# Forward pass of a three-layer recurrent, attention and mixture-of-experts network

A Trainium2 kernel in Tile, and a series of changes to it. Each change is traced through the code, then its result is given.

The kernel runs three layers on 512 tokens and ends in a mixture of 16 experts, in `moe`. For each expert, `gather` fetches up to 128 token rows into `xg`, TensorE transposes them, and `block` runs the gate, up and down matmuls on weights that `piece` splits into a high and a low part. `rest` handles further groups of 128 rows inside nested `tc.If` blocks, with unsplit weights read directly from `rg` and `rd`, and `scatter` writes each result to `yd`. Weights arrive by DMA into two slots each of `rg` and `rd`, one expert ahead. Semaphores come from the tracked accesses to each tile, and a slot passes to its tag's next tile only after every access to the old one; a `tc.If` is scheduled as one unit.

## The inputs

The reference program's inputs, by name, type and shape:

~~~text
x: float32 [1, 512, 1024]
mem: float32 [1, 256, 1024]
norm_mix_pre: float32 [2, 1024]
norm_mix_post: float32 [2, 1024]
norm_ffn_pre: float32 [2, 1024]
norm_ffn_post: float32 [2, 1024]
mem_norm: float32 [1024]
w_mem_kv: float32 [2, 1024, 512]
w_in_a: float32 [1, 1024, 1792]
conv_w: float32 [1, 4, 768]
conv_b: float32 [1, 768]
w_gate_r: float32 [1, 6, 128, 128]
b_gate_r: float32 [1, 768]
w_gate_i: float32 [1, 6, 128, 128]
b_gate_i: float32 [1, 768]
lru_lambda: float32 [1, 768]
norm_kv: float32 [1024]
w_kv_shared: float32 [1024, 512]
w_in_b: float32 [1, 1024, 1024]
sinks: float32 [1, 12]
w_out: float32 [2, 1024, 1024]
w_ffn_in: float32 [2, 1024, 5632]
w_ffn_out: float32 [2, 2816, 1024]
c_2: float32 [1, 1024]
ctx_2: float32 [1, 256, 1024]
c_ctx_2: float32 [1024]
w_ada_2: float32 [1, 1024, 6144]
b_ada_2: float32 [1, 6144]
g_pre_mix_2: float32 [1, 1024]
g_post_mix_2: float32 [1, 1024]
g_pre_ffn_2: float32 [1, 1024]
g_post_ffn_2: float32 [1, 1024]
w_in_2: float32 [1, 1024, 1536]
conv_w_2: float32 [1, 3, 512]
conv_b_2: float32 [1, 512]
w_q_2: float32 [1, 128, 4, 4]
w_k_2: float32 [1, 128, 4, 4]
w_v_2: float32 [1, 128, 4, 4]
w_if_fwd_2: float32 [1, 1536, 8]
b_if_fwd_2: float32 [1, 8]
w_if_bwd_2: float32 [1, 1536, 8]
b_if_bwd_2: float32 [1, 8]
mlstm_norm_w_2: float32 [1, 512]
mlstm_skip_2: float32 [1, 512]
w_fourier_2: float32 [1, 4, 128, 128]
w_out_2: float32 [1, 1024, 1024]
w_router_group_2: float32 [1, 1024, 4]
b_router_group_2: float32 [1, 4]
w_router_expert_2: float32 [1, 1024, 16]
b_router_expert_2: float32 [1, 16]
w_gate_2: float32 [1, 16, 1024, 512]
w_up_2: float32 [1, 16, 1024, 512]
w_down_2: float32 [1, 16, 512, 1024]
~~~

## The kernel

This version passes the check below. Parts that the changes do not touch are left out, as marked.

~~~python
import math
import numpy as np
import concourse.bass as bass
import concourse.tile as tile
from concourse import mybir
F32 = mybir.dt.float32
F32R = mybir.dt.float32r
I32 = mybir.dt.int32
AF = mybir.ActivationFunctionType
ALU = mybir.AluOpType
AX = mybir.AxisListType
PSUM = bass.MemoryType.PSUM
DRAM = bass.MemoryType.DRAM
P = 128
T = 512
D = 1024
NM = 256
DFF = 2816
EPS = 1e-6
NEG = -1e30
FFN_PARTS = [(0, 8), (8, 7), (15, 7)]
HEAD_ORDER = [0, 3, 1, 4, 2, 5, 6, 9, 7, 10, 8, 11]
Q_PERM = np.concatenate([np.arange(h * 64, h * 64 + 64) for h in HEAD_ORDER])
def _cols(v):
    return np.ascontiguousarray(v.reshape(-1, P).T)
def _feat(x):
    n = x.shape[0]
    return np.ascontiguousarray(x.T.reshape(-1, P, n).transpose(1, 0, 2))
def _wchunks(w, width=256):
    k, m = w.shape
    return np.ascontiguousarray(w.reshape(k // P, P, m // width, width).transpose(2, 1, 0, 3))
VEC = {}
CST = {}
CS1 = {}
CS2 = {}
NE = 16
ORDER_F = [0, 1, 2, 3, 4, 5]
ORDER_B = [1, 0, 5, 4, 3, 2]
def _pack(parts, table):
    at = 0
    out = []
    for name, a in parts:
        table[name] = (at, a.shape[1])
        at += a.shape[1]
        out.append(a)
    return np.ascontiguousarray(np.concatenate(out, 1))
def _consts():
# ... lines 48 to 52 left out
    C = np.ones((P, T), f)
    S = np.zeros((P, T), f)
# ... lines 55 to 77 left out
    def blk(x):
        return x.reshape(4, P, T).transpose(1, 0, 2).reshape(P, 4 * T).astype(f)
# ... lines 80 to 92 left out
def _consts3():
    f = np.float32
    m = np.arange(P)
    lt = (m[:, None] < m[None, :]).astype(f)
    io = np.broadcast_to(np.arange(4, dtype=f), (P, 4))
    eb = np.broadcast_to((np.arange(NE) * T).astype(f), (P, NE))
    return np.ascontiguousarray(np.concatenate([lt, io, eb], 1))
def _sincos():
    f = np.float32
    q = D // 4
    freq = (f(1.0) / (f(10000.0) ** (np.arange(q, dtype=f) / f(q)))).astype(f)
    rows, cols = T // 64, 64
    r = np.arange(rows, dtype=f)[:, None] * freq
    c = np.arange(cols, dtype=f)[:, None] * freq
    er = np.concatenate([np.sin(r), np.cos(r)], -1)
    ec = np.concatenate([np.sin(c), np.cos(c)], -1)
    emb = np.concatenate([np.broadcast_to(er[:, None], (rows, cols, D // 2)),
                          np.broadcast_to(ec[None], (rows, cols, D // 2))], -1)
    return emb.reshape(T, D).astype(f)
def _bdiag(w):
    out = np.zeros((4, P, P), w.dtype)
    w = w.reshape(4, 32, 4, 4)
    for b in range(32):
        out[:, 4 * b:4 * b + 4, 4 * b:4 * b + 4] = w[:, b]
    return np.ascontiguousarray(out.transpose(1, 0, 2))
def prep(i):
# ... lines 119 to 188 left out
    a["b_rt"] = np.ascontiguousarray(np.concatenate([i["b_router_group_2"][0], i["b_router_expert_2"][0]])[None])
    g = i["w_gate_2"][0].reshape(NE, 8, P, T)
    u = i["w_up_2"][0].reshape(NE, 8, P, T)
    a["w_gu"] = np.ascontiguousarray(np.concatenate([g, u], 3).transpose(0, 2, 1, 3))
    a["w_dn"] = np.ascontiguousarray(i["w_down_2"][0].reshape(NE, 4, P, D).transpose(0, 2, 1, 3))
    tab = D + np.arange(NE * T, dtype=np.int32)
    a["tab0"] = np.ascontiguousarray(tab.reshape(NE * T, 1))
    a["dest"] = np.ascontiguousarray(
        (np.arange(T, dtype=np.int32).reshape(4, P).T[:, :, None] * 2 + np.arange(2, dtype=np.int32)).reshape(P, 8))
    return a
class Kern:
    def __init__(self, tc, I, O, tap=None):
        self.tc, self.nc, self.I, self.O = tc, tc.nc, I, O
        self.tapf = tap
        self.fake = None
    def tap(self, name, ap):
        if self.tapf and name in self.O:
            self.nc.sync.dma_start(self.O[name], ap)
    def v(self, name):
        s, n = VEC[name]
        return self.vec[:, s:s + n]
    def c(self, name):
        if name in CST:
            s, n = CST[name]
            return self.cst[:, s:s + n]
        s, n = CS1[name]
        return self.cst1[:, s:s + n]
    def X1(self, shape, dt=F32):
        return self.px.tile([P, *shape], dt, name="X1")
    def split(self, hi, lo, src, scale=None):
        nc = self.nc
        if scale is None:
            ins = nc.scalar.copy(hi, src)
            nc.vector.tensor_sub(lo, src, hi.bitcast(F32))
            return ins
        else:
            nc.scalar.activation(hi, src, AF.Copy, scale=scale)
            nc.vector.scalar_tensor_tensor(lo, src, scale, hi.bitcast(F32), op0=ALU.mult, op1=ALU.subtract)
    def mm3(self, ps, wh, wl, xh, xl, start, stop):
        mm = self.nc.tensor.matmul
        mm(ps, lhsT=wh, rhs=xh, start=start, stop=False)
        mm(ps, lhsT=wh, rhs=xl, start=False, stop=False)
        mm(ps, lhsT=wl, rhs=xh, start=False, stop=stop)
    def wload(self, src, K, gain=None):
        nc = self.nc
        raw = self.pw.tile([P, K, 256], F32, name="wraw", bufs=self.rawb)
        nc.sync.dma_start(raw, src)
        out = []
        for k0 in range(0, K, 4):
            n = min(4, K - k0)
            hi = self.pw.tile([P, 4, 256], F32R, name="whi", bufs=self.wbufs)
            lo = self.pw.tile([P, 4, 256], F32R, name="wlo", bufs=self.wbufs)
            if gain is None:
                self.split(hi[:, :n], lo[:, :n], raw[:, k0:k0 + n])
            else:
                for k in range(n):
                    self.split(hi[:, k], lo[:, k], raw[:, k0 + k], gain[:, k0 + k:k0 + k + 1])
            out.append((hi, lo))
        return out
    def dense(self, chunks, K, xh, xl, N, evac, first=4, gain=None, order=None):
        M = len(chunks) * 2
# ... lines 250 to 253 left out
        while i < M:
# ... lines 255 to 258 left out
            for m in grp:
                if m // 2 not in loaded:
                    loaded[m // 2] = self.wload(chunks[m // 2], K, gain)
                ps.append(self.pps.tile([P, T], F32, name="mm", bufs=6))
            for k in range(K):
                for m, p in zip(grp, ps):
                    hi, lo = loaded[m // 2][k // 4]
                    o = (m % 2) * P
                    self.mm3(p[:, :N], hi[:, k % 4, o:o + P], lo[:, k % 4, o:o + P], xh[:, k, :N], xl[:, k, :N],
                             k == 0, k == K - 1)
            for m, p in zip(grp, ps):
                evac(m, p[:, :N])
    def rsqrt(self, y, x, w):
        nc = self.nc
        t = self.pt.tile([P, w], I32, name="rs_t", bufs=2)
        a = self.pt.tile([P, w], F32, name="rs_a", bufs=2)
        nc.vector.tensor_scalar(t, x.bitcast(I32), 1, None, op0=ALU.logical_shift_right)
        nc.vector.tensor_scalar(y.bitcast(I32), t, -1.0, 1597463007.0, op0=ALU.mult, op1=ALU.add)
        for _ in range(3):
            nc.vector.tensor_mul(a, y, y)
            nc.vector.scalar_tensor_tensor(a, a, -0.5, x, op0=ALU.mult, op1=ALU.mult)
            nc.vector.scalar_tensor_tensor(y, a, 1.5, y, op0=ALU.add, op1=ALU.mult)
    def rstd_row(self, accs, N, out, dim=D):
        nc = self.nc
        nt = N // P
        ps = self.pps.tile([P, T], F32, name="ax", bufs=2)
# ... lines 285 to 288 left out
        x = self.pt.tile([P, 4], F32, name="rs_x", bufs=2)
        y = self.pt.tile([P, 4], F32, name="rs_y", bufs=2)
        nc.vector.tensor_scalar(x[:, :nt], ps[:, :nt], 1.0 / dim, EPS, op0=ALU.mult, op1=ALU.add)
        self.rsqrt(y[:, :nt], x[:, :nt], nt)
        dg = self.pt.tile([P, 4, P], F32, name="tmp", bufs=self.tb)
        nc.vector.tensor_mul(dg[:, :nt], self.c("ident")[:, None, :].to_broadcast([P, nt, P]),
                             y[:, :nt, None].to_broadcast([P, nt, P]))
        ps2 = self.pps.tile([P, T], F32, name="ax", bufs=2)
        nc.tensor.matmul(ps2[:, :N], lhsT=self.ones, rhs=dg[:, :nt].rearrange("p a b -> p (a b)"), start=True, stop=True)
        nc.scalar.copy(out, ps2[:, :N])
    def tmp(self, n=T):
        t = self.pt.tile([P, T], F32, name="tmp", bufs=self.tb)
        return t[:, :n]
    def sq_acc(self, acc, src, first):
        nc = self.nc
        if first:
            nc.scalar.activation(acc, src, AF.Square)
        else:
            s = self.tmp(acc.shape[-1])
            nc.scalar.activation(s, src, AF.Square)
            nc.gpsimd.tensor_add(acc, acc, s)
    def acc_tile(self, n=T):
        t = self.pt.tile([P, T], F32, name="acc", bufs=2)
        return t[:, :n]
    def row_tile(self, n=T):
        t = self.pt.tile([P, T], F32, name="rrow", bufs=2)
        return t[:, :n]
    def post_norm(self, mix, acc, gain, h, next_gain, last=None):
# ... lines 317 to 320 left out
        if last is None:
            xh = self.p1.tile([P, 8, T], F32R, name="xh")
            xl = self.p1.tile([P, 8, T], F32R, name="xl")
        acc2 = self.acc_tile() if last is None else last
        for c in range(8):
            t = self.tmp()
            nc.vector.scalar_tensor_tensor(t, mix[:, c], gain[:, c:c + 1], rr, op0=ALU.mult, op1=ALU.mult)
            (nc.gpsimd if c % 2 else nc.vector).tensor_add(h[:, c], h[:, c], t)
            if last is None:
                self.split(xh[:, c], xl[:, c], h[:, c], None if next_gain is None else next_gain[:, c:c + 1])
            self.sq_acc(acc2, h[:, c], c == 0)
        if last is not None:
            return acc2
        rr2 = self.row_tile()
        self.rstd_row([acc2], T, rr2)
        return xh, xl, rr2
    def out_proj(self, chunks, yh, yl):
        mix = self.X1([8, T])
        acc = self.acc_tile()
        def evac(m, ps):
            self.sq_acc(acc, ps, m == 0)
            self.nc.vector.tensor_copy(mix[:, m], ps)
        self.dense(chunks, 8, yh, yl, T, evac)
        return mix, acc
    def ffn(self, l, xh, xl, rr):
# ... lines 346 to 349 left out
        for p, (s, n) in enumerate(FFN_PARTS):
            ah = self.p1.tile([P, 8, T], F32R, name="ah")
            al = self.p1.tile([P, 8, T], F32R, name="al")
            gt = {}
            def evac(m, ps):
                j = m // 2
                t = self.tmp()
                if m % 2 == 0:
                    nc.vector.tensor_mul(t, ps, rr)
                    nc.scalar.activation(t, t, AF.Silu)
                    gt[j] = t
                else:
                    nc.vector.tensor_mul(t, ps, rr)
                    (nc.gpsimd if j % 2 else nc.vector).tensor_mul(t, t, gt.pop(j))
                    self.split(ah[:, j], al[:, j], t)
            self.dense([self.I[f"w_fi{l}"][s + j] for j in range(n)], 8, xh, xl, T, evac, first=first)
            for _ in range(4):
# ... lines 367 to 369 left out
            def evac2(m, ps):
                if p == 0:
                    nc.vector.tensor_copy(mix[:, m], ps)
                else:
                    nc.vector.tensor_add(mix[:, m], mix[:, m], ps)
                if last:
                    self.sq_acc(acc, mix[:, m], m == 0)
            self.dense([self.I[f"w_fo{l}_{p}"][j] for j in range(4)], n, ah, al, T, evac2, first=2)
        return mix, acc
    def mem_kv(self):
# ... lines 380 to 382 left out
        mh = self.p1.tile([P, 8, NM], F32R, name="ah")
        ml = self.p1.tile([P, 8, NM], F32R, name="al")
        acc = self.acc_tile(NM)
        for c in range(8):
            self.split(mh[:, c], ml[:, c], mt[:, c], self.v("mem_norm")[:, c:c + 1])
            self.sq_acc(acc, mt[:, c], c == 0)
        rr = self.row_tile(NM)
        self.rstd_row([acc], NM, rr)
        self.mk, self.mv = [], []
        for l in range(2):
            mk = self.p1.tile([P, 2, NM], F32, name=f"mk{l}")
            mv = self.p1.tile([P, 2, 256], F32, name=f"mv{l}")
            self.mk.append(mk)
            self.mv.append(mv)
            def evac(m, ps):
                if m < 2:
                    nc.vector.tensor_mul(mk[:, m], ps, rr)
                    return
                t = self.tmp(NM)
                nc.vector.tensor_mul(t, ps, rr)
                pt = self.pps.tile([P, T], F32, name="ax", bufs=2)
                for b in range(2):
                    nc.tensor.transpose(pt[:, b * P:(b + 1) * P], t[:, b * P:(b + 1) * P], self.c("ident"))
                nc.scalar.copy(mv[:, :, (m - 2) * P:(m - 1) * P], pt[:, :256].rearrange("p (b f) -> p b f", b=2))
            self.dense([self.I[f"w_mem{l}"][j] for j in range(2)], 8, mh, ml, NM, evac)
    def pv_evac(self, pls, yh, yl, c):
        for r, ps in enumerate(pls):
            s = slice(64 * r, 64 * r + 64)
            self.nc.scalar.copy(yh[s, c], ps[s])
            self.nc.vector.tensor_sub(yl[s, c], ps[s], yh[s, c].bitcast(F32))
    def mem_attn(self, l, mq, yh, yl):
        nc = self.nc
        mk, mv = self.mk[l], self.mv[l]
        for c in range(2):
            pts = [self.p1.tile([P, 2, T], F32, name="pT", bufs=2) for _ in range(2)]
            for tp in range(2):
                pss = [self.pps.tile([P, 2, NM], F32, name="mm", bufs=6) for _ in range(2)]
# ... lines 420 to 424 left out
                for r in range(2):
                    ps = pss[r]
                    st = self.pt.tile([P, 3, 2], F32, name="at_s", bufs=3)
                    nc.vector.reduce_max(st[:, 0], ps, axis=AX.X)
                    nc.vector.tensor_scalar(st[:, 0], st[:, 0], -0.125, None, op0=ALU.mult)
                    e = self.pt.tile([P, 2, NM], F32, name="tmp", bufs=self.tb)
# ... lines 431 to 434 left out
                    px = self.pps.tile([P, 2, 2, P], F32, name="ax", bufs=2)
# ... lines 436 to 441 left out
            for r in range(2):
                ps = self.pps.tile([P, T], F32, name="mm", bufs=6)
# ... lines 444 to 447 left out
    def log_sigmoid_cols(self, out, x, n):
        nc = self.nc
        t = self.p1.tile([P, 4, n], F32, name="ls")
# ... lines 451 to 463 left out
    def layer_a(self, h):
        nc = self.nc
        I = self.I
        xh = self.p1.tile([P, 8, T], F32R, name="xh")
        xl = self.p1.tile([P, 8, T], F32R, name="xl")
# ... lines 469 to 475 left out
        kv = self.p1.tile([P, 4, T], F32, name="kv")
        wg = kv[:, :3].rearrange("p a (b c) -> p (a b) c", b=4).rearrange("p (a j) c -> p a j c", j=2)
        nc.sync.dma_start(wg, I["w_gate"])
        lam = self.p1.tile([P, 3, 6], F32, name="lam")
# ... lines 480 to 482 left out
        hb = self.p1.tile([P, 2, 6], F32, name="hb")
# ... lines 484 to 487 left out
        sc = self.p1.tile([P, 8, T], F32, name="ah")
        av, vv, zv = {}, {}, {}
        mq = hs[:, 6:8]
        def lru1(c):
# ... lines 492 to 499 left out
            pr = [self.pps.tile([P, T], F32, name="ax", bufs=2) for _ in range(2)]
# ... lines 501 to 514 left out
        def lru2(c):
            z, v, a = zv[c], vv[c], av[c]
            nc.scalar.activation(z, z, AF.Sqrt)
            nc.vector.memset(z[:, 0:1], 1.0)
            nc.vector.scalar_tensor_tensor(v, v, 0.5, z, op0=ALU.mult, op1=ALU.mult)
            nc.vector.tensor_tensor_scan(hs[:, c], a, v, 0.0, op0=ALU.mult, op1=ALU.add)
        xrs = {}
        st = {}
        def evac(m, ps):
# ... lines 524 to 531 left out
            elif m < 8:
                nc.vector.tensor_mul(mq[:, m - 6], ps, rr)
                if m == 7:
                    st["yh"] = self.p1.tile([P, 8, T], F32R, name="ah")
                    st["yl"] = self.p1.tile([P, 8, T], F32R, name="al")
# ... lines 537 to 553 left out
    def rope(self, out, src):
        nc = self.nc
        ps = self.pps.tile([P, T], F32, name="ax", bufs=2)
        nc.tensor.matmul(ps, lhsT=self.c("perm"), rhs=src, start=True, stop=True)
        t = self.tmp()
        nc.vector.tensor_mul(t, ps, self.c("ropes"))
        nc.gpsimd.tensor_mul(out, src, self.c("ropec"))
        nc.gpsimd.tensor_add(out, out, t)
    def layer_b(self, h, xh, xl, rr, acc2):
        nc = self.nc
        I = self.I
        kv = self.p1.tile([P, 4, T], F32, name="kv")
        kT = kv[:, :2]
        vt = kv[:, 2:].rearrange("p a (b c) -> p (a b) c", b=2)
        sk = self.p1.tile([P, 12], F32, name="sk")
        nc.sync.dma_start(sk, I["sinks"].to_broadcast([P, 12]))
        def evac_kv(m, ps):
            t = self.tmp()
            nc.vector.tensor_mul(t, ps, rr)
            if m < 2:
                self.rope(kT[:, m], t)
                return
            pt = self.pps.tile([P, 4, P], F32, name="ax", bufs=2)
            for b in range(4):
                nc.tensor.transpose(pt[:, b], t[:, b * P:(b + 1) * P], self.c("ident"))
            nc.scalar.copy(vt[:, :, (m - 2) * P:(m - 1) * P], pt)
        self.dense([I["w_kv"][j] for j in range(2)], 8, xh, xl, T, evac_kv, gain=self.v("norm_kv"))
        qm = self.X1([8, T])
        yh = self.p1.tile([P, 8, T], F32R, name="ah")
        yl = self.p1.tile([P, 8, T], F32R, name="al")
        def swa(c):
            kc = c // 3
            pls = [self.pps.tile([P, T], F32, name="mm", bufs=6) for _ in range(2)]
            skc = sk[:, 2 * c:2 * c + 2]
            for np_ in range(2):
                pss = [self.pps.tile([P, 2, 256], F32, name="mm", bufs=6) for _ in range(2)]
# ... lines 590 to 596 left out
                for r in range(2):
                    ps = pss[r]
                    e = self.pt.tile([P, 2, 256], F32, name="tmp", bufs=self.tb)
                    st = self.pt.tile([P, 5, 2], F32, name="sw_s", bufs=3)
# ... lines 601 to 615 left out
                    px = self.pps.tile([P, 2, 2, P], F32, name="ax", bufs=2)
                    pT = self.pt.tile([P, 2, 2, P], F32, name="tmp", bufs=self.tb)
# ... lines 618 to 634 left out
        def evac_q(m, ps):
            if m >= 6:
                nc.vector.tensor_mul(qm[:, m], ps, rr)
                if m == 7:
                    self.mem_attn(1, qm[:, 6:8], yh, yl)
                return
            t = self.tmp()
            nc.vector.tensor_mul(t, ps, rr)
            self.rope(qm[:, m], t)
            swa(m)
# ... lines 645 to 650 left out
        for f in range(2):
            po = self.p1.tile([P, 4, T], F32, name="kv")
# ... lines 653 to 657 left out
    def c2(self, name):
        s, n = CS2[name]
        return self.cst2[:, s:s + n]
    def ada_start(self):
        nc = self.nc
        self.sc = self.pt.tile([P, 2, 8], F32, name="silc")
        for j, n in enumerate(("c", "c_ctx")):
            nc.scalar.activation(self.sc[:, j], self.v(n), AF.Silu)
        self.ada_next = 0
    def ada_step(self):
# ... lines 668 to 672 left out
        raw = self.pw.tile([P, 8, 256], F32, name="wraw", bufs=self.rawb)
        nc.sync.dma_start(raw, self.I["w_ada"][j])
        for w in range(2 if j < 8 else 1):
# ... lines 676 to 682 left out
            ps = self.pps.tile([P, T], F32, name="ax", bufs=2)
# ... lines 684 to 688 left out
            else:
                r, o = divmod((j - 8) * 256, D)
                ro = self.pt.tile([1, 3, 256], F32, name="rowt", bufs=1)
# ... lines 692 to 700 left out
    def conv3(self, out, x, n, st):
        nc = self.nc
        for c in range(4):
            y = self.tmp(n)
            nc.scalar.activation(y, x[:, c], AF.Identity, bias=self.v("conv_b_2")[:, c:c + 1],
                                 scale=self.v("conv2_w1")[:, c:c + 1])
            nc.vector.scalar_tensor_tensor(y[:, 1:], x[:, c, :n - 1], self.v("conv2_w0")[:, c:c + 1], y[:, 1:],
                                           op0=ALU.mult, op1=ALU.add)
            nc.vector.scalar_tensor_tensor(y[:, :n - 1], x[:, c, 1:], self.v("conv2_w2")[:, c:c + 1], y[:, :n - 1],
                                           op0=ALU.mult, op1=ALU.add)
            nc.scalar.activation(out[:, c], y, AF.Silu)
    def features(self, xm, act, n, q, k, v, G, c0):
        nc = self.nc
        for w, (src, dst) in enumerate(((act, q), (act, k), (xm, v))):
            for c in range(4):
                ps = self.pps.tile([P, T], F32, name="mm", bufs=6)
                nc.tensor.matmul(ps[:, :n], lhsT=self.wqkv[:, w, c], rhs=src[:, c], start=True, stop=True)
                nc.scalar.copy(dst[:, c], ps[:, :n])
        ps = self.pps.tile([P, T], F32, name="ax", bufs=2)
# ... lines 720 to 727 left out
        for t in range(n // P):
            for src, dst in ((k, self.ktok), (v, self.vext)):
                px = self.pps.tile([P, 4, P], F32, name="mm", bufs=6)
# ... lines 731 to 733 left out
    def mix_in(self, h, acc):
        nc, tc, I = self.nc, self.tc, self.I
        gs = self.pm.tile([P, 2, 8], F32, name="gs")
        for w in range(2):
            nc.vector.scalar_tensor_tensor(gs[:, w], self.modc[:, w, 8:16], 1.0, self.v("g_pre_mix_2"),
                                           op0=ALU.add, op1=ALU.mult)
        def modulate(dh, dl, src, w, n, rr):
            for c in range(8):
                t = self.tmp(n)
                sh = self.modc[:, w, c:c + 1]
                nc.vector.scalar_tensor_tensor(t, src[:, c], gs[:, w, c:c + 1], rr, op0=ALU.mult, op1=ALU.mult)
                nc.scalar.activation(dh[:, c], t, AF.Identity, bias=sh)
                nc.vector.scalar_tensor_tensor(dl[:, c], t, sh, dh[:, c].bitcast(F32), op0=ALU.add, op1=ALU.subtract)
        with tc.tile_pool(name="pa", bufs=1) as pa, tc.tile_pool(name="pw2", bufs=1) as pw:
            self.pw = pw
            self.wqkv = pa.tile([P, 3, 4, P], F32, name="wqkv")
            nc.sync.dma_start(self.wqkv, I["w_qkv"])
            self.wif = pa.tile([P, 12, P], F32, name="wif")
            nc.sync.dma_start(self.wif, I["w_if"])
            wfo = self.pt.tile([P, 4, P], F32, name="tmp", bufs=self.tb)
            nc.sync.dma_start(wfo, I["w_four"])
            dftc = pa.tile([P, 2, P], F32, name="dftc")
            nc.sync.dma_start(dftc, I["dftc"])
            ab = pa.tile([P, 4, 2, P], F32, name="ab")
            for j in range(2):
                ps = self.pps.tile([P, 4, P], F32, name="mm", bufs=6)
                nc.tensor.matmul(ps, lhsT=dftc[:, j], rhs=wfo, start=True, stop=True)
                nc.scalar.copy(ab[:, :, j], ps)
            NC = 256
# ... lines 763 to 765 left out
            qkv = self.pm.tile([P, 3, 4, NC], F32, name="X2")
            c3 = self.pm.tile([P, 2, 8, NC], F32R, name="X3")
# ... lines 768 to 781 left out
            xl = self.pm.tile([P, 8, T], F32R, name="X2")
            modulate(xh, xl, h, 0, T, rr)
            xu = self.pm.tile([P, 2, 4, T], F32, name="X4")
            xm, u = xu[:, 0], xu[:, 1]
            def evac(m, ps):
                if m < 4:
                    nc.vector.tensor_copy(xm[:, m], ps)
                    if m == 3:
                        self.conv3(self.act, xm, T, None)
                elif m < 8:
                    nc.scalar.activation(self.sz[:, m - 4], ps, AF.Silu)
                else:
                    nc.vector.tensor_copy(u[:, m - 8], ps)
            self.dense([I["w_in2"][j] for j in range(6)], 8, xh, xl, T, evac)
            qk = self.pm.tile([P, 2, 4, T], F32, name="X2")
# ... lines 797 to 800 left out
            for t in range(4):
                for g in range(0, 4, 2):
                    ps = self.pps.tile([P, 2, 256], F32, name="mm", bufs=6)
# ... lines 804 to 807 left out
    def gate_rows(self, pb):
        nc = self.nc
        W = 768
        ig, f = self.G
        a01 = pb.tile([64, W], F32, name="gM")
        nc.sync.dma_start(a01, self.I["a01"][0:64])
        b = pb.tile([64, W], F32, name="gb")
        t = pb.tile([64, W], F32, name="gt")
        t1 = pb.tile([P, W], F32, name="gT1")
        t2 = pb.tile([P, W], F32, name="gT2")
        sm = pb.tile([64, 4, 6], F32, name="gsm")
# ... lines 819 to 825 left out
        M = pb.tile([64, W], F32, name="gM")
# ... lines 827 to 829 left out
        F, B = slice(0, 32), slice(32, 64)
# ... lines 831 to 854 left out
        dg = pb.tile([64, 8, 6], F32, name="gdg")
        nc.vector.tensor_mul(dg, self.c2("rowsel")[0:64, :, None].to_broadcast([64, 8, 6]),
                             dc[:, None, :].to_broadcast([64, 8, 6]))
        ps = self.pps.tile([P, T], F32, name="ax", bufs=2)
        nc.tensor.matmul(ps[:, :48], lhsT=self.ones[0:64], rhs=dg.rearrange("p a b -> p (a b)"), start=True, stop=True)
        self.decay = self.pk.tile([P, 8, 6], F32, name="decay")
        nc.vector.tensor_copy(self.decay, ps[:, :48].rearrange("p (a b) -> p a b", b=6))
        self.colt = self.pk.tile([P, 6, 2, P], F32, name="colt")
        for ch in range(6):
            px = self.pps.tile([P, 2, P], F32, name="ax", bufs=2)
# ... lines 865 to 867 left out
        self.mh = self.pk.tile([64, T], F32R, name="mh")
        self.ml = self.pk.tile([64, T], F32R, name="mlo")
# ... lines 870 to 872 left out
        self.selr = self.pk.tile([64, 8, P], F32R, name="selr")
        for j in range(2):
            ss = self.pt.tile([P, 4, P], F32, name="tmp", bufs=self.tb)
            nc.sync.dma_start(ss[0:64], self.I["sel"][0:64, 4 * j:4 * j + 4])
            nc.scalar.copy(self.selr[:, 4 * j:4 * j + 4], ss[0:64])
    def col(self, ch, kind, d, h):
        r = 64 * (kind % 2) + 32 * d + h
        return self.colt[:, ch, kind // 2, r:r + 1]
    def mlstm(self, pb):
        nc = self.nc
        scale = P ** -0.5
        for h in range(4):
            hout = pb.tile([P, 4, P], F32, name="hout", bufs=2)
            s_ps = self.pps.tile([P, 4, P], F32, name="mm", bufs=6)
# ... lines 887 to 889 left out
            s_sb = pb.tile([P, 4, P], F32, name="ssb", bufs=2)
            nc.scalar.activation(s_sb, s_ps, AF.Copy, scale=scale)
            for d in range(2):
                r = 4 * d + h
                order = (ORDER_F, ORDER_B)[d]
                kw = pb.tile([P, 5, P], F32, name="kw", bufs=2)
                C = pb.tile([P, 5, 132], F32, name="C", bufs=2)
                for j in range(5):
                    ch = order[j]
                    nc.vector.tensor_scalar(kw[:, j], self.ktok[:, ch, h], self.col(ch, 1, d, h), None, op0=ALU.mult)
                    cps = self.pps.tile([P, T], F32, name="mm", bufs=6)
# ... lines 901 to 907 left out
                mps = self.pps.tile([P, 4, P], F32, name="ax", bufs=2)
                nc.tensor.matmul(mps, lhsT=self.selr[:, r], rhs=self.mh, start=True, stop=False)
                nc.tensor.matmul(mps, lhsT=self.selr[:, r], rhs=self.ml, start=False, stop=True)
                dd = pb.tile([P, 4, P], F32, name="dd", bufs=2)
# ... lines 912 to 917 left out
                for ch in range(4):
                    pos = order.index(2 + ch) - 1
                    p1 = self.pps.tile([P, 2, 256], F32, name="mm", bufs=6)
# ... lines 921 to 923 left out
                    nm = pb.tile([P, 132], F32, name="nm", bufs=3)
# ... lines 925 to 936 left out
            mv = pb.tile([P, 4, 2], F32, name="lnmv", bufs=2)
            rs = pb.tile([P, 4], F32, name="lnr", bufs=2)
            for ch in range(4):
                bs = pb.tile([P, 6], F32, name="lnbs", bufs=2)
                nc.vector.bn_stats(bs, hout[:, ch])
                nc.vector.bn_aggr(mv[:, ch], bs)
            va = pb.tile([P, 4], F32, name="lnva", bufs=2)
            nc.vector.tensor_scalar(va, mv[:, :, 1], EPS, None, op0=ALU.add)
            self.rsqrt(rs, va, 4)
            hps = self.pps.tile([P, T], F32, name="ax", bufs=2)
# ... lines 947 to 955 left out
    def fourier(self):
        nc = self.nc
        ct = self.c2("ct").rearrange("p (a b) -> p a b", b=T)
        st = self.c2("st").rearrange("p (a b) -> p a b", b=T)
        for g in range(4):
            ps = self.pps.tile([P, T], F32, name="mm", bufs=6)
            for t in range(4):
                for j, m in enumerate((ct, st)):
                    nc.tensor.matmul(ps, lhsT=self.pq[:, t, g, j * P:(j + 1) * P], rhs=m[:, t], start=t + j == 0,
                                     stop=t + j == 4)
            self.split(self.yh[:, 4 + g], self.yl[:, 4 + g], ps)
    def row_bcast(self, out, r):
        self.nc.sync.dma_start(out, self.modr[r:r + 1].to_broadcast([P, D]))
    def cols_rstd(self, out, ssq, n=4):
        nc = self.nc
        x = self.pt.tile([P, 4], F32, name="rs_x", bufs=2)
        nc.vector.tensor_scalar(x, ssq, 1.0 / D, EPS, op0=ALU.mult, op1=ALU.add)
        self.rsqrt(out, x, 4)
    def mix_out(self, h):
        nc, tc, I = self.nc, self.tc, self.I
        with tc.tile_pool(name="pc", bufs=1) as pc:
            rows = pc.tile([P, 3, D], F32, name="rows")
# ... lines 978 to 980 left out
            for t in range(4):
                for f in range(2):
                    px = self.pps.tile([P, 4, P], F32, name="mm", bufs=6)
                    for c in range(4):
                        nc.tensor.transpose(px[:, c], h[:, 4 * f + c, t * P:(t + 1) * P], self.c("ident"))
                    nc.scalar.copy(self.x3[:, t, f * T:(f + 1) * T], px)
            y = self.pm.tile([P, 4, D], F32, name="X2")
            ssq = pc.tile([P, 3, 4], F32, name="ssq")
            for f in range(2):
                ps = [self.pps.tile([P, T], F32, name="mm", bufs=6) for _ in range(4)]
                for kk in range(2):
                    raw = pc.tile([P, 4, T], F32, name="wraw2", bufs=2)
                    nc.sync.dma_start(raw, I["w_out2"][f, kk])
                    for k in range(4):
                        hi = pc.tile([P, T], F32R, name="whi2", bufs=6)
                        lo = pc.tile([P, T], F32R, name="wlo2", bufs=6)
                        self.split(hi, lo, raw[:, k])
                        kc = 4 * kk + k
                        for t in range(4):
                            s = slice(t * P, (t + 1) * P)
                            self.mm3(ps[t], self.yh[:, kc, s], self.yl[:, kc, s], hi, lo, kc == 0, kc == 7)
                for t in range(4):
                    nc.vector.tensor_copy(y[:, t, f * T:(f + 1) * T], ps[t])
# ... lines 1004 to 1006 left out
            rs = pc.tile([P, 2, 4], F32, name="rs")
# ... lines 1008 to 1014 left out
            hT = pc.tile([P, 8, T], F32, name="hT")
            for t in range(4):
# ... lines 1017 to 1020 left out
                for f in range(2):
                    px = self.pps.tile([P, 4, P], F32, name="mm", bufs=6)
                    for c in range(4):
                        o = (4 * f + c) * P
                        nc.tensor.transpose(px[:, c], y[:, t, o:o + P], self.c("ident"))
                    nc.scalar.copy(hT[:, 4 * f:4 * f + 4, t * P:(t + 1) * P], px)
            self.tap("h2", y)
            wr = pc.tile([P, 8, 20], F32, name="wr")
            nc.sync.dma_start(wr, I["w_rt"])
            br = pc.tile([P, 20], F32, name="br")
            nc.sync.dma_start(br, I["b_rt"].to_broadcast([P, 20]))
            lps = self.pps.tile([P, 4, 20], F32, name="ax", bufs=2)
# ... lines 1033 to 1035 left out
            lg = pc.tile([P, 4, 20], F32, name="lg")
            nc.vector.tensor_add(lg, lps, br[:, None].to_broadcast([P, 4, 20]))
            self.route(pc, lg)
    def route(self, pc, lg):
        nc = self.nc
        g, e = lg[:, :, 0:4], lg[:, :, 4:20].rearrange("p t (g j) -> p t g j", j=4)
        c3 = pc.tile([P, P + 20], F32, name="c3")
        nc.sync.dma_start(c3, self.I["cst3"])
        lt, io, eb = c3[:, :P], c3[:, P:P + 4], c3[:, P + 4:]
        dest = self.pm2.tile([P, 8], I32, name="dest")
# ... lines 1046 to 1048 left out
        def t4(*sh):
            n[0] += 1
            return pc.tile([P, *sh], F32, name=f"rt{n[0]}")
        def b4(x):
            return x[:, :, None].to_broadcast([P, 4, 4])
        def first_max(x):
            mx, oh, ix = t4(4), t4(4, 4), t4(4)
            nc.vector.reduce_max(mx, x, axis=AX.X)
            nc.vector.tensor_tensor(oh, x, b4(mx), op=ALU.is_equal)
            nc.vector.scalar_tensor_tensor(oh, oh, -100.0, io_b, op0=ALU.mult, op1=ALU.add)
            nc.vector.tensor_reduce(ix, oh, axis=AX.X, op=ALU.min)
            nc.vector.tensor_tensor(oh, oh, b4(ix), op=ALU.is_equal)
            return mx, oh
# ... lines 1062 to 1082 left out
        A = [t4(4, 16), t4(4, 16)]
# ... lines 1084 to 1088 left out
        AA = t4(4, 16)
        nc.vector.tensor_add(AA, A[0], A[1])
        rp = self.pps.tile([P, 5, 16], F32, name="ax", bufs=2)
        for t in range(4):
            for u in range(t):
                nc.tensor.matmul(rp[:, t], lhsT=self.ones, rhs=AA[:, u], start=u == 0, stop=False)
            nc.tensor.matmul(rp[:, t], lhsT=lt, rhs=AA[:, t], start=t == 0, stop=True)
        for t in range(4):
            nc.tensor.matmul(rp[:, 4], lhsT=self.ones, rhs=AA[:, t], start=t == 0, stop=t == 3)
# ... lines 1098 to 1100 left out
        pos, posi = t4(4, 2), self.pm2.tile([P, 4, 2], I32, name="posi")
# ... lines 1102 to 1107 left out
        for t in range(4):
            for k in range(2):
# ... lines 1110 to 1112 left out
                for o in sc:
                    self.tc.declare_no_dep(i.ins, o.ins, reason="other slots")
                sc.append(i)
        ti = pc.tile([64, P], I32, name="ti")
        nc.sync.dma_start(ti, self.tab.rearrange("(r s) o -> r (s o)", s=P))
        tf = pc.tile([64, P], F32, name="tf")
        nc.vector.tensor_copy(tf, ti)
        tp = self.pps.tile([P, 64], F32, name="ax", bufs=2)
# ... lines 1121 to 1124 left out
    def moe(self, O):
        nc, tc, I = self.nc, self.tc, self.I
        with tc.tile_pool(name="pe", bufs=1) as pe:
            cnts = [nc.values_load(self.cnt[0:1, e:e + 1], min_val=0, max_val=T) for e in range(NE)]
            def gather(i):
                xg = pe.tile([P, D], F32, name="xg", bufs=2)
                nc.gpsimd.indirect_dma_start(out=xg, out_offset=None, in_=self.h2d[:],
                                             in_offset=bass.IndirectOffsetOnAxis(ap=self.srci[:, i:i + 1], axis=0))
                return xg
            def scatter(i, yo):
                nc.gpsimd.indirect_dma_start(out=self.yd[:],
                                             out_offset=bass.IndirectOffsetOnAxis(ap=self.dsti[:, i:i + 1], axis=0),
                                             in_=yo, in_offset=None)
            def transposed(src, n, split):
                out = []
                for f in range(n // 4):
                    px = self.pps.tile([P, 4, P], F32, name="ax", bufs=2)
                    for c in range(4):
                        o = (4 * f + c) * P
                        nc.tensor.transpose(px[:, c], src[:, o:o + P], self.c("ident"))
                    hi = pe.tile([P, 4, P], F32R if split else F32, name="tph" if split else "tpf", bufs=5 if split else 3)
                    if split:
                        lo = pe.tile([P, 4, P], F32R, name="tpl", bufs=5)
                        self.split(hi, lo, px)
                        out.append((hi, lo))
                    else:
                        nc.scalar.copy(hi, px)
                        out.append((hi, None))
                return out
            def block(i, xt, gu, dn, fast, between=None):
                ps = [self.pps.tile([P, T], F32, name="mm", bufs=6) for _ in range(2)]
                for k in range(8):
                    hi, lo = xt[k // 4]
                    w = gu(k)
                    for j in range(2):
                        s = slice(j * T, (j + 1) * T)
                        if fast:
                            self.mm3(ps[j], hi[:, k % 4], lo[:, k % 4], w[0][:, s], w[1][:, s], k == 0, k == 7)
                        else:
                            nc.tensor.matmul(ps[j], lhsT=hi[:, k % 4], rhs=w[:, s], start=k == 0, stop=k == 7)
                a = pe.tile([P, T], F32, name="a", bufs=2)
                nc.scalar.activation(a, ps[0], AF.Silu)
                nc.vector.tensor_mul(a, a, ps[1])
                if between:
                    between()
                (at,) = transposed(a, 4, fast)
                yo = pe.tile([P, D], F32, name="yo", bufs=4)
                ps = [self.pps.tile([P, T], F32, name="mm", bufs=6) for _ in range(2)]
                for k in range(4):
                    w = dn(k)
                    for j in range(2):
                        s = slice(j * T, (j + 1) * T)
                        if fast:
                            self.mm3(ps[j], at[0][:, k], at[1][:, k], w[0][:, s], w[1][:, s], k == 0, k == 3)
                        else:
                            nc.tensor.matmul(ps[j], lhsT=at[0][:, k], rhs=w[:, s], start=k == 0, stop=k == 3)
                nc.scalar.copy(yo[:, :T], ps[0])
                nc.vector.tensor_copy(yo[:, T:], ps[1])
                return yo
            raws, cache, xts = {}, {}, {}
            def load(e, j, after=None):
                if j == 0:
                    rg = pe.tile([P, 8, D], F32, name="rg", bufs=2)
                    rd = pe.tile([P, 4, D], F32, name="rd", bufs=2)
                    raws[e] = (rg, rd)
                rg, rd = raws[e]
                k = 2 * (j % 4)
                if j < 4:
                    i = nc.sync.dma_start(rg[:, k:k + 2], I["w_gu"][e][:, k:k + 2])
                else:
                    i = nc.sync.dma_start(rd[:, k:k + 2], I["w_dn"][e][:, k:k + 2])
                if after is not None:
                    tc.add_manual_dep(i.ins, after.ins.name,
                                      mybir.DependencyInfo(mybir.DependencyClass.Sync, mybir.DependencyReason.DATA),
                                      reason="pace")
            def piece(e, which, k, ahead=False):
                if (e, which, k) not in cache:
                    hi = pe.tile([P, D], F32R, name="ehi", bufs=4)
                    lo = pe.tile([P, D], F32R, name="elo", bufs=4)
                    ins = self.split(hi, lo, raws[e][which][:, k])
                    cache[e, which, k] = (hi, lo, ins)
                hi, lo, ins = cache[e, which, k]
                n = 8 * which + k
                if not ahead and e + 1 < NE:
                    if n == 0:
                        load(e + 1, 0)
                    elif n in (4, 6, 8, 10, 11):
                        load(e + 1, (4, 6, 8, 10, 11).index(n) + 1, ins)
                return hi, lo
            def rest(e, b):
                with tc.If(cnts[e] > b * P):
                    rg, rd = raws[e]
                    xt = transposed(gather(4 * e + b), 8, False)
                    scatter(4 * e + b, block(4 * e + b, xt, lambda k: rg[:, k], lambda k: rd[:, k], False))
                    if b < 3:
                        rest(e, b + 1)
            xgs = {0: gather(0)}
            for j in range(6):
                load(0, j)
            xts[0] = transposed(xgs[0], 8, True)
            for e in range(NE):
                nxt = e + 1 < NE
                if nxt:
                    xgs[e + 1] = gather(4 * (e + 1))
                if e:
                    scatter(4 * (e - 1), yo)
                def between():
                    if nxt:
                        xts[e + 1] = transposed(xgs[e + 1], 8, True)
                yo = block(4 * e, xts[e], lambda k: piece(e, 0, k), lambda k: piece(e, 1, k), True, between)
                if nxt:
                    for k in range(2):
                        piece(e + 1, 0, k, True)
                rest(e, 1)
            scatter(4 * (NE - 1), yo)
        with tc.tile_pool(name="pf", bufs=1) as pf:
            row = pf.tile([P, D], F32, name="row")
            self.row_bcast(row, 3)
            ssq = pf.tile([P, 4], F32, name="ssq")
            rs = pf.tile([P, 4], F32, name="rs")
            ys = []
            for t in range(4):
                yi = pf.tile([P, 2, D], F32, name="yi", bufs=4)
# ... lines 1248 to 1259 left out
    def second(self, h, acc):
        nc, tc, I = self.nc, self.tc, self.I
        with tc.tile_pool(name="pq", bufs=1) as pq:
            self.pq_ = pq
            self.G = [pq.tile([64, 768], F32, name=f"G{j}") for j in range(2)]
            self.ktok = pq.tile([P, 6, 4, P], F32, name="ktok")
            self.vext = pq.tile([P, 6, 4, 129], F32, name="vext")
            nc.vector.memset(self.vext[:, :, :, P:P + 1], 1.0)
            self.act = pq.tile([P, 4, T], F32, name="act")
            self.sz = pq.tile([P, 4, T], F32, name="sz")
# ... lines 1270 to 1276 left out
            self.yh = self.pm.tile([P, 8, T], F32R, name="X3")
            self.yl = self.pm.tile([P, 8, T], F32R, name="X4")
            n2 = sum(n for _, n in CS2.values())
            with tc.tile_pool(name="pk", bufs=1) as pk:
                self.pk = pk
                self.cst2 = pk.tile([P, n2], F32, name="cst2")
                nc.sync.dma_start(self.cst2, I["cst2"])
                with tc.tile_pool(name="pg", bufs=1) as pg:
                    self.gate_rows(pg)
                with tc.tile_pool(name="pb", bufs=1) as pb:
                    self.wis = pb.tile([P, 4, 8], F32, name="wis")
# ... lines 1288 to 1298 left out
    def run(self):
# ... lines 1300 to 1303 left out
        with tc.tile_pool(name="p0", bufs=1) as p0, tc.tile_pool(name="pm2", bufs=1) as pm2, \
                tc.tile_pool(name="px", bufs=1) as px, \
                tc.tile_pool(name="pd", bufs=1, space=DRAM) as pd, \
                tc.tile_pool(name="pps", bufs=1, space=PSUM) as pps:
# ... lines 1308 to 1310 left out
            self.vec = p0.tile([P, nv], F32, name="vec")
            nc.sync.dma_start(self.vec, self.I["vec"])
            self.ones = p0.tile([P, P], F32, name="ones")
            nc.vector.memset(self.ones, 1.0)
            self.cst = p0.tile([P, ncst], F32, name="cst")
            self.modc = p0.tile([P, 2, 16], F32, name="modc")
            acc2 = p0.tile([P, T], F32, name="acc2")
            self.wk = pm2.tile([P, 2, 4], F32, name="wk")
            self.cnt = pm2.tile([1, 16], I32, name="cnt")
            self.dsti = pm2.tile([P, 64], I32, name="dsti")
            self.srci = pm2.tile([P, 64], I32, name="srci")
            self.tab = pd.tile([NE * T, 1], I32, name="tab")
            self.h2d = pd.tile([T, D], F32, name="h2d")
            self.yd = pd.tile([D + NE * T, D], F32, name="yd")
            self.modr = pd.tile([4, D], F32, name="modr")
            with tc.tile_pool(name="ph", bufs=1) as ph:
                h = ph.tile([P, 8, T], F32, name="h")
                with tc.tile_pool(name="pt1", bufs=1) as pt, tc.tile_pool(name="p1", bufs=1) as p1, \
                        tc.tile_pool(name="pw", bufs=1) as pw:
                    self.pt, self.p1, self.pw = pt, p1, pw
                    if self.fake is None:
# ... lines 1332 to 1336 left out
                        self.cst1 = p1.tile([P, n1], F32, name="cst1")
# ... lines 1338 to 1342 left out
                        self.tap("hB2", h)
                    else:
                        nc.sync.dma_start(h, self.I["fake"])
                        nc.sync.dma_start(self.cst, self.I["cst"])
# ... lines 1347 to 1358 left out
                with tc.tile_pool(name="pt2", bufs=1) as pt, tc.tile_pool(name="pm", bufs=1) as pm:
                    self.pt, self.pm = pt, pm
                    self.second(h, acc)
            with tc.tile_pool(name="pt3", bufs=1) as pt:
                self.pt = pt
                self.moe(self.O["out"])
def kernel(**inputs):
    import concourse.bacc as bacc
    from concourse.bass_utils import run_bass_kernel_spmd
    arrays = prep({k: np.asarray(v) for k, v in inputs.items()})
    nc = bacc.Bacc("TRN2", target_bir_lowering=False, num_devices=1)
    I = {k: nc.dram_tensor(k + "_in", a.shape, mybir.dt.from_np(a.dtype), kind="ExternalInput").ap()
         for k, a in arrays.items()}
    out = nc.dram_tensor("out_0", (T, D), F32, kind="ExternalOutput").ap()
    with tile.TileContext(nc) as tc:
        Kern(tc, I, {"out": out}).run()
    r = run_bass_kernel_spmd(nc, [{k + "_in": a for k, a in arrays.items()}], core_ids=[0])
    return r.results[0]["out_0"].reshape(1, T, D)
~~~

## The check

Each version is built for the chip and then run in the instruction-level simulator with its race detector on. The run must end, and the outputs must be finite and agree with the reference within bounds. A version can fail by a data race (a PSUM bank conflict among them), a semaphore race, a deadlock, NaN or inf, wrong values, a read of memory that it has not written, or a refusal by the build. The simulator fills memory that was never written with NaN and refuses most reads of bytes that still belong to an earlier tile. Tile gives a tile its slot at its first write; tiles of one tag take their slots in the order in which the code first writes them, while other ready work may be reordered; a deadlock over slots is found when the kernel is built.

## Change 1, to the kernel above

~~~diff
--- before.py
+++ after.py
@@ -218,9 +218,8 @@
     def split(self, hi, lo, src, scale=None):
         nc = self.nc
         if scale is None:
-            ins = nc.scalar.copy(hi, src)
+            nc.scalar.copy(hi, src)
             nc.vector.tensor_sub(lo, src, hi.bitcast(F32))
-            return ins
         else:
             nc.scalar.activation(hi, src, AF.Copy, scale=scale)
             nc.vector.scalar_tensor_tensor(lo, src, scale, hi.bitcast(F32), op0=ALU.mult, op1=ALU.subtract)
~~~

The change makes `split` discard the instruction returned by `nc.scalar.copy` and return nothing in the unscaled branch, so `piece` caches `None` and `load` receives `after=None`. Two things are to be checked: whether the DMAs into `rg` and `rd` are ordered correctly against earlier readers without the manual dependency, and whether every caller of `split` accepts `None` as its result.

Expert `e + 1` gets new `rg` and `rd` tiles in `load`; each tag has two slots, so they replace those of expert `e - 1`. The readers there are the splits of `piece` and the matmuls of `rest(e - 1, 1)`, all issued before `block(4 * e, ...)`, where `load(e + 1, 0)` stands. A slot passes on only after every access to its old tile. The manual dependency tied a DMA into expert `e + 1`'s tile to a split reading expert `e`'s, which is another slot, and `load(e + 1, 0)` never carried one. The refills stay ordered without it.

The printed calls of `split` in `wload`, `post_norm`, `ffn`, `mem_kv`, `fourier`, `mix_out` and `transposed` are bare statements. Of the printed callers, only `piece` keeps the value, as the third entry of `cache[e, which, k]`, and hands it only to `load`. There `if after is not None:` skips `tc.add_manual_dep`, so `None` is accepted. `hi` and `lo` are written by the same two instructions.

Verdict: it passes the check.

Result: the version passed the check.

## Change 2, on top of change 1

~~~diff
--- before.py
+++ after.py
@@ -1167,7 +1167,7 @@
                 if between:
                     between()
                 (at,) = transposed(a, 4, fast)
-                yo = pe.tile([P, D], F32, name="yo", bufs=4)
+                yo = pe.tile([P, D], F32, name="yo", bufs=2)
                 ps = [self.pps.tile([P, T], F32, name="mm", bufs=6) for _ in range(2)]
                 for k in range(4):
                     w = dn(k)
@@ -1179,63 +1179,45 @@
                             nc.tensor.matmul(ps[j], lhsT=at[0][:, k], rhs=w[:, s], start=k == 0, stop=k == 3)
                 nc.scalar.copy(yo[:, :T], ps[0])
                 nc.vector.tensor_copy(yo[:, T:], ps[1])
-                return yo
+                scatter(i, yo)
             raws, cache, xts = {}, {}, {}
-            def load(e, j, after=None):
-                if j == 0:
-                    rg = pe.tile([P, 8, D], F32, name="rg", bufs=2)
-                    rd = pe.tile([P, 4, D], F32, name="rd", bufs=2)
-                    raws[e] = (rg, rd)
-                rg, rd = raws[e]
-                k = 2 * (j % 4)
-                if j < 4:
-                    i = nc.sync.dma_start(rg[:, k:k + 2], I["w_gu"][e][:, k:k + 2])
-                else:
-                    i = nc.sync.dma_start(rd[:, k:k + 2], I["w_dn"][e][:, k:k + 2])
-                if after is not None:
-                    tc.add_manual_dep(i.ins, after.ins.name,
-                                      mybir.DependencyInfo(mybir.DependencyClass.Sync, mybir.DependencyReason.DATA),
-                                      reason="pace")
-            def piece(e, which, k, ahead=False):
+            def loads(e):
+                rg = pe.tile([P, 8, D], F32, name="rg", bufs=2)
+                rd = pe.tile([P, 4, D], F32, name="rd", bufs=2)
+                for k in range(0, 8, 2):
+                    nc.sync.dma_start(rg[:, k:k + 2], I["w_gu"][e][:, k:k + 2])
+                for k in range(0, 4, 2):
+                    nc.sync.dma_start(rd[:, k:k + 2], I["w_dn"][e][:, k:k + 2])
+                raws[e] = (rg, rd)
+            def piece(e, which, k):
                 if (e, which, k) not in cache:
                     hi = pe.tile([P, D], F32R, name="ehi", bufs=4)
                     lo = pe.tile([P, D], F32R, name="elo", bufs=4)
-                    ins = self.split(hi, lo, raws[e][which][:, k])
-                    cache[e, which, k] = (hi, lo, ins)
-                hi, lo, ins = cache[e, which, k]
-                n = 8 * which + k
-                if not ahead and e + 1 < NE:
-                    if n == 0:
-                        load(e + 1, 0)
-                    elif n in (4, 6, 8, 10, 11):
-                        load(e + 1, (4, 6, 8, 10, 11).index(n) + 1, ins)
-                return hi, lo
+                    self.split(hi, lo, raws[e][which][:, k])
+                    cache[e, which, k] = (hi, lo)
+                return cache[e, which, k]
             def rest(e, b):
                 with tc.If(cnts[e] > b * P):
                     rg, rd = raws[e]
                     xt = transposed(gather(4 * e + b), 8, False)
-                    scatter(4 * e + b, block(4 * e + b, xt, lambda k: rg[:, k], lambda k: rd[:, k], False))
+                    block(4 * e + b, xt, lambda k: rg[:, k], lambda k: rd[:, k], False)
                     if b < 3:
                         rest(e, b + 1)
-            xgs = {0: gather(0)}
-            for j in range(6):
-                load(0, j)
-            xts[0] = transposed(xgs[0], 8, True)
+            loads(0)
+            xts[0] = transposed(gather(0), 8, True)
             for e in range(NE):
                 nxt = e + 1 < NE
                 if nxt:
-                    xgs[e + 1] = gather(4 * (e + 1))
-                if e:
-                    scatter(4 * (e - 1), yo)
+                    loads(e + 1)
+                    xg = gather(4 * (e + 1))
                 def between():
                     if nxt:
-                        xts[e + 1] = transposed(xgs[e + 1], 8, True)
-                yo = block(4 * e, xts[e], lambda k: piece(e, 0, k), lambda k: piece(e, 1, k), True, between)
+                        xts[e + 1] = transposed(xg, 8, True)
+                block(4 * e, xts[e], lambda k: piece(e, 0, k), lambda k: piece(e, 1, k), True, between)
                 if nxt:
                     for k in range(2):
-                        piece(e + 1, 0, k, True)
+                        piece(e + 1, 0, k)
                 rest(e, 1)
-            scatter(4 * (NE - 1), yo)
         with tc.tile_pool(name="pf", bufs=1) as pf:
             row = pf.tile([P, D], F32, name="row")
             self.row_bcast(row, 3)
~~~

The change moves `scatter` into `block`, cuts `yo` to two slots, and replaces the paced `load` calls with one unpaced `loads(e + 1)` at the top of each iteration. Two things are to be checked: whether `rg` and `rd` slots are refilled only after the last reads by `piece` and `rest`, and whether each `yo` slot is rewritten only after its `scatter` has read it.

`loads(e + 1)` makes `rg` and `rd` at the top of iteration `e`, and with two slots per tag they replace those of expert `e - 1`. Those tiles are read by twelve `piece` splits and by the matmuls of `rest(e - 1, 1)`, all issued before that line. The slots are released only after these reads, and the six DMAs wait for the release. `rest(e, 1)` reads expert `e`'s pair in the other slots and writes no `rg` or `rd`, and `piece(e + 1, 0, k)` reads what `loads(e + 1)` brought. The refills are ordered.

A `yo` tile is filled by `nc.scalar.copy(yo[:, :T], ps[0])` and `nc.vector.tensor_copy(yo[:, T:], ps[1])`, and its one reader, `scatter(i, yo)`, now ends `block`. The slot is released on that DMA's completion; the Trainium skill's DMA page makes the full semaphore count the sign of it. The main tile's scatter precedes `rest(e, 1)`, so none is held across it. Its three `yo` tiles rotate over two slots.

Verdict: it passes the check.

Result: the version passed the check.

## Change 3, on top of change 2

~~~diff
--- before.py
+++ after.py
@@ -1126,7 +1126,7 @@
         with tc.tile_pool(name="pe", bufs=1) as pe:
             cnts = [nc.values_load(self.cnt[0:1, e:e + 1], min_val=0, max_val=T) for e in range(NE)]
             def gather(i):
-                xg = pe.tile([P, D], F32, name="xg", bufs=2)
+                xg = pe.tile([P, D], F32, name="xg", bufs=3)
                 nc.gpsimd.indirect_dma_start(out=xg, out_offset=None, in_=self.h2d[:],
                                              in_offset=bass.IndirectOffsetOnAxis(ap=self.srci[:, i:i + 1], axis=0))
                 return xg
@@ -1203,16 +1203,18 @@
                     block(4 * e + b, xt, lambda k: rg[:, k], lambda k: rd[:, k], False)
                     if b < 3:
                         rest(e, b + 1)
+            xgs = {0: gather(0), 1: gather(4)}
             loads(0)
-            xts[0] = transposed(gather(0), 8, True)
+            xts[0] = transposed(xgs[0], 8, True)
             for e in range(NE):
                 nxt = e + 1 < NE
+                if e + 2 < NE:
+                    xgs[e + 2] = gather(4 * (e + 2))
                 if nxt:
                     loads(e + 1)
-                    xg = gather(4 * (e + 1))
                 def between():
                     if nxt:
-                        xts[e + 1] = transposed(xg, 8, True)
+                        xts[e + 1] = transposed(xgs[e + 1], 8, True)
                 block(4 * e, xts[e], lambda k: piece(e, 0, k), lambda k: piece(e, 1, k), True, between)
                 if nxt:
                     for k in range(2):
~~~

The change gives `xg` three slots and issues each expert's first gather two iterations ahead, keeping the tiles in `xgs`. Two things are to be checked: whether every first write of `xg`, including those by `rest` inside `tc.If`, can obtain a slot while prefetched tiles are held, and whether pool `pe` fits in SBUF with the third `xg` slot.

At `e = 0`, `xgs[0]` is transposed before the loop, `xgs[1]` by `between` inside `block(0, ...)`, and `xgs[2]` is gathered at the iteration's top. The only reader of `xgs[2]` is `between` in iteration 1, after `rest(0, 1)`. That `tc.If` nests b = 1, 2, 3 and is scheduled as one unit. Its gathers write three `xg` tiles, which take a slot each in a tag of three. It therefore needs three free slots at its start, and two are free.

The circle closes through tag order. Releasing `xgs[2]` needs its transposes, which write `px` tiles of tag `ax`; the unit's own `ax` tiles come earlier in the code, so those transposes wait for the unit. `block(4, ...)` waits likewise for `mm` tiles, so expert 1's splits fill the four `ehi` slots and stop. `loads(2)` needs expert 0's `rg` and `rd`, which the unit has yet to read.

For space, `pe` takes 182,272 of about 212,992 B, below the printed kernel's 186,368. The build finds a deadlock over slots.

Verdict: it deadlocks.

Result: the version deadlocked.

~~~text
DeadlockException: Deadlock detected!
Tile ehi_11887 (needed by I-11889, InstTensorCopy from kernel.py::221) is waiting for a slot of tag 'ehi' (without tag= or offset=, a tile's tag is its name) of pool 'pe' (bufs=4); all of that tag's slots are held by ehi_11644, ehi_11648, ehi_11867, ehi_11877.
Tile xg_11653 (needed by I-11652, BassTileConditionalBlock from kernel.py::1200) is waiting for a slot of tag 'xg' (without tag= or offset=, a tile's tag is its name) of pool 'pe' (bufs=3); only 1 of that tag's slots is held (by xg_11472), but this control-flow block can't start until as many are free as its body uses.
Tile rg_11845 (needed by I-11847, InstDMACopy from kernel.py::1188) is waiting for a slot of tag 'rg' (without tag= or offset=, a tile's tag is its name) of pool 'pe' (bufs=2); all of that tag's slots are held by rg_11446, rg_11476.
[cut]
~~~

## Change 4, on top of change 2

~~~diff
--- before.py
+++ after.py
@@ -1167,7 +1167,7 @@
                 if between:
                     between()
                 (at,) = transposed(a, 4, fast)
-                yo = pe.tile([P, D], F32, name="yo", bufs=2)
+                yo = pe.tile([P, D], F32, name="yo", bufs=4)
                 ps = [self.pps.tile([P, T], F32, name="mm", bufs=6) for _ in range(2)]
                 for k in range(4):
                     w = dn(k)
@@ -1179,7 +1179,7 @@
                             nc.tensor.matmul(ps[j], lhsT=at[0][:, k], rhs=w[:, s], start=k == 0, stop=k == 3)
                 nc.scalar.copy(yo[:, :T], ps[0])
                 nc.vector.tensor_copy(yo[:, T:], ps[1])
-                scatter(i, yo)
+                return yo
             raws, cache, xts = {}, {}, {}
             def loads(e):
                 rg = pe.tile([P, 8, D], F32, name="rg", bufs=2)
@@ -1200,24 +1200,28 @@
                 with tc.If(cnts[e] > b * P):
                     rg, rd = raws[e]
                     xt = transposed(gather(4 * e + b), 8, False)
-                    block(4 * e + b, xt, lambda k: rg[:, k], lambda k: rd[:, k], False)
+                    scatter(4 * e + b, block(4 * e + b, xt, lambda k: rg[:, k], lambda k: rd[:, k], False))
                     if b < 3:
                         rest(e, b + 1)
+            xgs = {0: gather(0)}
             loads(0)
-            xts[0] = transposed(gather(0), 8, True)
+            xts[0] = transposed(xgs[0], 8, True)
             for e in range(NE):
                 nxt = e + 1 < NE
                 if nxt:
+                    xgs[e + 1] = gather(4 * (e + 1))
                     loads(e + 1)
-                    xg = gather(4 * (e + 1))
+                if e:
+                    scatter(4 * (e - 1), yo)
                 def between():
                     if nxt:
-                        xts[e + 1] = transposed(xg, 8, True)
-                block(4 * e, xts[e], lambda k: piece(e, 0, k), lambda k: piece(e, 1, k), True, between)
+                        xts[e + 1] = transposed(xgs[e + 1], 8, True)
+                yo = block(4 * e, xts[e], lambda k: piece(e, 0, k), lambda k: piece(e, 1, k), True, between)
                 if nxt:
                     for k in range(2):
                         piece(e + 1, 0, k)
                 rest(e, 1)
+            scatter(4 * (NE - 1), yo)
         with tc.tile_pool(name="pf", bufs=1) as pf:
             row = pf.tile([P, D], F32, name="row")
             self.row_bcast(row, 3)
~~~

The change has `block` return `yo`, defers each expert's main `scatter` to the next iteration, raises `yo` to four slots, and places the next gather before `loads(e + 1)`. Two things are to be checked: whether `yo` from `block(4 * e, ...)` stays intact across `rest(e, 1)` until its `scatter`, and whether pool `pe` fits in SBUF with four `yo` slots.

The tile returned by `block(4 * e, ...)` is read by `scatter(4 * (e - 1), yo)` in the next iteration, before the name `yo` is bound again. `rest(e, 1)` stands between. Its levels b = 1, 2, 3 are scheduled as one unit, and each hands its own tile directly to `scatter`, so the unit uses three `yo` slots. The previous expert's tile was scattered at the top of iteration `e`, so only the current one is held: 4 - 1 = 3 slots are free, and the unit can start. The held slot is not given out before its scatter completes. Fifteen main scatters run in the loop, and `scatter(4 * (NE - 1), yo)` issues the sixteenth.

Per partition, `yo` is 4 × 4,096 = 16,384 B and `xg` 8,192. With `tph` and `tpl` 20,480, `tpf` 6,144, `a` 4,096, `rg` 65,536, `rd` 32,768, `ehi` and `elo` 32,768, `pe` takes 186,368 B. Those are exactly the tags and slot counts of `pe` in the printed kernel, beside the same open pools, so it fits.

Verdict: it passes the check.

Result: the version passed the check.
